# A change to a kernel

A Trainium2 kernel in raw Bass. Each change is traced through the code before it is run; then its result is given, and at the end why.

## The inputs

From the reference program:

~~~python
D_MODEL = 2048
BATCH = 1
SEQ = 256
DEPTH = 1
HEAD_DIM = 128
D_MIX = D_MODEL
N_MIX_HEADS = D_MIX // HEAD_DIM
N_GMLP_GROUPS = N_MIX_HEADS // 4
N_RET_HEADS = (N_MIX_HEADS - N_GMLP_GROUPS) // 2
N_MLA_HEADS = N_MIX_HEADS - N_GMLP_GROUPS - N_RET_HEADS
RET_WIDTH = N_RET_HEADS * HEAD_DIM
MLA_WIDTH = N_MLA_HEADS * HEAD_DIM
GMLP_WIDTH = N_GMLP_GROUPS * HEAD_DIM
Q_LORA_RANK = D_MODEL // 4
KV_LORA_RANK = 512
QK_NOPE_DIM = 128
QK_ROPE_DIM = 64
V_HEAD_DIM = HEAD_DIM
QK_HEAD_DIM = QK_NOPE_DIM + QK_ROPE_DIM
CHUNK = 128
BLOCK_Q = 128
D_FF = ((8 * D_MODEL // 3 + 255) // 256) * 256
ROPE_BASE = 10000.0
EPS = 1e-6
IN_SIZES = [RET_WIDTH, RET_WIDTH, RET_WIDTH, RET_WIDTH,
            Q_LORA_RANK, KV_LORA_RANK, QK_ROPE_DIM,
            GMLP_WIDTH, GMLP_WIDTH]
IN_SPLITS = [int(s) for s in np.cumsum(IN_SIZES)[:-1]]
D_IN = int(sum(IN_SIZES))
kernel_name = "hybrid_retention_mla_gmlp_swiglu"
_drawn_inputs = setup_inputs
def setup_inputs(seed: int = 0) -> dict:
    key = jax.random.key(seed)
    ks = jax.random.split(key, 20)
    f32 = jnp.float32
    def w(k, shape, fan_in):
        return jax.random.normal(k, shape, f32) * (fan_in ** -0.5)
    def gain(k, shape):
        return 1.0 + 0.02 * jax.random.normal(k, shape, f32)
    L = DEPTH
    tri = jnp.tril(jnp.ones((CHUNK, CHUNK), f32))
    w_s = jax.random.normal(ks[10], (L, N_GMLP_GROUPS, CHUNK, CHUNK), f32) * (CHUNK ** -0.5) * tri
    return {
        "x": jax.random.normal(ks[0], (BATCH, SEQ, D_MODEL), f32),
        "positions": jnp.broadcast_to(jnp.arange(SEQ, dtype=jnp.int32), (BATCH, SEQ)),
        "attn_norm": gain(ks[1], (L, D_MODEL)),
        "w_in": w(ks[2], (L, D_MODEL, D_IN), D_MODEL),
        "mla_q_norm": gain(ks[3], (L, Q_LORA_RANK)),
        "w_uq": w(ks[4], (L, Q_LORA_RANK, N_MLA_HEADS * QK_HEAD_DIM), Q_LORA_RANK),
        "mla_kv_norm": gain(ks[5], (L, KV_LORA_RANK)),
        "w_ukv": w(ks[6], (L, KV_LORA_RANK, N_MLA_HEADS * (QK_NOPE_DIM + V_HEAD_DIM)), KV_LORA_RANK),
        "gmlp_v_norm": gain(ks[7], (L, GMLP_WIDTH)),
        "gmlp_w_s": w_s,
        "gmlp_b_s": 1.0 + 0.02 * jax.random.normal(ks[11], (L, N_GMLP_GROUPS, CHUNK), f32),
        "mix_norm": gain(ks[12], (L, D_MIX)),
        "w_out": w(ks[13], (L, D_MIX, D_MODEL), D_MIX),
        "ffn_norm": gain(ks[14], (L, D_MODEL)),
        "w_gate": w(ks[15], (L, D_MODEL, D_FF), D_MODEL),
        "w_up": w(ks[16], (L, D_MODEL, D_FF), D_MODEL),
        "w_down": w(ks[17], (L, D_FF, D_MODEL), D_FF),
        "final_norm": gain(ks[18], (D_MODEL,)),
    }
def setup_inputs(seed=0):
    import zlib
    import numpy as np
    out = dict(_drawn_inputs(seed))
    spreads = {}
    factors = {'mla_q_norm': 6.444,
     'mla_kv_norm': 4.258,
     'gmlp_v_norm': 8.0,
     'gmlp_b_s': 8.0,
     'mix_norm': 4.099,
     'ffn_norm': 4.75,
     'final_norm': 2.828}
    for name, (base, spread) in spreads.items():
        noise = np.random.default_rng([zlib.crc32(name.encode()), seed]).standard_normal(out[name].shape)
        drawn = base * np.exp(spread * noise) if base else spread * noise
        out[name] = __import__('jax').numpy.asarray(drawn.astype(out[name].dtype))
    for name, factor in factors.items():
        out[name] = (out[name] * factor).astype(out[name].dtype)
    return out
~~~

## The kernel

This version passes the check below. Parts that the changes do not touch are left out, as marked.

~~~python
from contextlib import ExitStack
import numpy as np
import concourse.bass as bass
from concourse import mybir
F32 = mybir.dt.float32
F32R = mybir.dt.float32r
I32 = mybir.dt.int32
ACT = mybir.ActivationFunctionType
ALU = mybir.AluOpType
AX = mybir.AxisListType
P = 128
TOK = 2
D = 2048
KT = D // P
COLS = 512
KC = 4
RING = 4
AHEAD = 3
RH, MH, GH = 6, 6, 4
QK = 192
PE_W = 64
D_FF = 5632
FS = D_FF // COLS
HKT = D_FF // P
EPS = 1e-6
G_ATTN, G_Q, G_KV, G_MIX, G_FFN, G_BS, G_ROWS = 0, 16, 20, 24, 40, 56, 60
IN_ORDER = [list(range(8))] + [[5, 0, 6, 1, 7, 2, 3, 4]] * 2
IN_SUMS = (5, 6, 7)
NI = len(IN_SUMS)
FIRST = (1, 0, 3, 2)
# ... lines 31 to 36 left out
FB = KT // 2
DN0 = FF0 + FS * FB
N_CHUNKS = DN0 + HKT
SUMS = (0, 2, 4, 5)
NS = len(SUMS)
BY_DMA = 3
DQ = HKT // 2
DSUMS = ((0, 4, 7, 10, 13, 16), (0, 3, 6, 9, 11, 14, 16))
DSUM_AT = [DQ * h + q for h in range(2) for q in DSUMS[h]]
ACT_OUT = 768
C_BASE, GU_BASE, GV_BASE = 3072, 4160, 4672
C_W = [512, 288, 288]
OUT_ORDER = [(0, 0), (1, 0), (0, 1), (1, 1), (0, 2), (1, 2), (0, 3), (1, 3)] + [
    (s, g) for s in (2, 3) for g in range(4)]
READERS = {"rt": "a", "rs": "v", "ro": "a", "cq": "av", "ck": "av", "pt": "a",
           "ms": "v", "ptr": "a", "mo": "a", "gs": "v", "yt": "av", "xt2": "av", "xs2": "a"}
UNITS = {}
def in_sum(n):
    g, p = divmod(n, 8)
    return (g - 1) * NI + p // 2 if g and p < 5 and p % 2 == 0 else None
def put(step, *units):
    UNITS.setdefault(step, []).extend(units)
# ... lines 59 to 79 left out
XS_SPLIT = {59: 0, 60: 1, 63: 2, 64: 3}
MID = 51
ORDER = [u for s in sorted(UNITS) for u in UNITS[s]]
INDEX = {u: n for n, u in enumerate(ORDER)}
def ring(n):
    return n - sum(FF0 + BY_DMA + FB * i < n for i in range(1, FS))
def slot_user(n):
    r = ring(n) - RING
    return next(m for m in range(n) if ring(m) == r and not (FF0 + FB <= m < DN0 and (m - FF0) % FB == BY_DMA))
def read_by(engine, n):
    return sum(engine in READERS[u[0]] for u in ORDER[:n + 1])
def build(nc, t):
    with ExitStack() as ctx:
        base = (nc.sbuf_base + 31) // 32 * 32
        def at(name, offset, shape, dt=F32):
            return nc.alloc_sbuf_tensor_at(name, [P, *shape], dt, offset=base + offset)
        def sem(name):
            return ctx.enter_context(nc.semaphore(name))
        K = 1024
        raw = [at(f"raw{i}", 8 * K * i, [KC, COLS]) for i in range(RING)]
# ... lines 100 to 144 left out
        def qT(h):
            c = 1536 + (h % 3) * 256
            return z_ret[:, h // 3, c:c + 256]
# ... lines 148 to 171 left out
        SG = Z4 + 9 * K + 512
# ... lines 173 to 181 left out
        SM = H0 + 64 * K
# ... lines 183 to 186 left out
        S = at("stats", SM + 1664, [192])
# ... lines 188 to 190 left out
        def stat(n):
            nonlocal st
            st += n
            assert st <= 192
            return S[:, st - n:st]
        eps, pos_f = stat(1), stat(TOK)
        smax, nmax, psums, rinv = stat(2), stat(2), stat(2), stat(6)
        ss_x2, ss_x3 = stat(8), stat(8)
        class Norm:
            def __init__(self, name, n):
                self.ss, self.rms, self.r = stat(n), stat(n), stat(n)
                self.squared = sem(f"{name}_squared")
                self.summed = sem(f"{name}_summed")
                self.rooted = sem(f"{name}_rooted")
                self.ready = sem(f"{name}_rstd")
        nx, ncq, nck, nx2, nx3 = (Norm(n, TOK) for n in ("x", "cq", "ck", "x2", "x3"))
        nret, nmla = Norm("ret", TOK * RH), Norm("mla", TOK * MH)
        ngv = Norm("gv", TOK * GH)
        ngm = Norm("gm", TOK * GH)
        ps = ctx.enter_context(nc.psum_tensor("ps", [P, 8, 512], F32))
        bank = [ps[:, i, :] for i in range(8)]
        late_bank = [bank[3], bank[1]]
        def unit_bank(u):
            return bank[4 + INDEX[u] % 4]
        raw_in = [sem(f"raw_in{i}") for i in range(4)]
        half_in, warm_set = [sem(f"half_in{i}") for i in range(3)], sem("warm_set")
        block_in = sem("block_in")
        first_hi, first_lo, half_hi, half_lo = sem("first_hi"), sem("first_lo"), sem("half_hi"), sem("half_lo")
        xT_first = sem("xT_first")
# ... lines 220 to 245 left out
        res_step = sem("res_step")
        down_done = sem("down_done")
        proj_done, proj_free = sem("proj_done"), sem("proj_free")
        angles, sines, trig = sem("angles"), sem("sines"), sem("trig")
# ... lines 250 to 253 left out
        masked, exped, inverted = sem("masked"), sem("exped"), sem("inverted")
        ws_masked, gv_ready, gm_sum = sem("ws_masked"), sem("gv_ready"), sem("gm_sum")
        mla_ready, gm_ready = sem("mla_ready"), sem("gm_ready")
        gained, scaled_act, scaled_dve = sem("gained"), sem("scaled_act"), sem("scaled_dve")
        table_set, out_done = sem("table_set"), sem("out_done")
        ACC_C, ACC_G, ACC_O = 12, 18, 22
        DONE_C, DONE_G, DONE_O = 0, 3, 5
        x_v = t["x"].rearrange("b (t p) c -> p (b t) c", p=P)
        xT_v = t["xT"].rearrange("p (k n) -> p k n", k=KT)
        out_v = t["out"].rearrange("b (t p) c -> p (b t) c", p=P)
        w = {n: t[n].rearrange("l (k p) n -> p (l k) n", p=P)
             for n in ("w_in", "w_uq", "w_ukv", "w_out")}
        w_dn = t["w_dn"].rearrange("(a p) c -> p a c", p=P)
        w_i3 = t["w_i3"].rearrange("(a p) c -> p a c", p=P)
        w_gu = t["w_gu"].rearrange("(a p) c -> p a c", p=P)
        def width(n):
            if C0 <= n < UQ0:
                return C_W[(n - C0) // 4]
            return 384 if UQ0 <= n < UKV0 else COLS
        block = ctx.enter_context(nc.Block())
        @block.sync
        def _(sp):
            def load(n, slot, src):
                sp.wait_ge(chunk_used, n - (RING - 1))
                k, c = src.shape[1], src.shape[2]
                sp.dma_start(raw[slot][:, 0:k, 0:c], src).then_inc(raw_in[slot], 16)
            def load_rows(n, slot, src):
                sp.wait_ge(chunk_used, n - (RING - 1))
                sp.dma_start(raw[slot][:].rearrange("p a b -> p (a b)").unsqueeze(1), src).then_inc(raw_in[slot], 16)
            def load_x(k):
                sp.dma_start(xT_raw[:, 2 * k:2 * k + 2, :], xT_v[:, 2 * k:2 * k + 2, :]).then_inc(xT_in[k], 16)
            for n in range(3):
                load_x(n)
                if n == 0:
                    for j, landed in ((1, block_in), (0, half_in[0])):
                        sp.dma_start(raw[0][:, j:j + 1, :].rearrange("p a b -> p (a b)").unsqueeze(1),
                                     w_i3[:, 0:1, j * COLS:(j + 1) * COLS]).then_inc(landed, 16)
                for j, landed in ((0, half_in[n]), (2, raw_in[n])):
                    if n + j == 0:
                        continue
                    sp.dma_start(raw[n][:, j:j + 2, :].rearrange("p a b -> p (a b)").unsqueeze(1),
                                 w_i3[:, n:n + 1, j * COLS:(j + 2) * COLS]).then_inc(landed, 16)
            load_x(3)
            sp.dma_start(raw[3][:].rearrange("p a b -> p (a b)").unsqueeze(1), w_i3[:, 3:4, :]).then_inc(raw_in[3], 16)
            load_x(RING)
            for n in range(RING, C0):
                load_rows(n, n % 4, w_i3[:, n:n + 1, :])
                if n + 1 < FB:
                    load_x(n + 1)
                if n in (8, 9):
                    sp.dma_start(xin[:, n - 8, :], x_v[:, n - 8, :]).then_inc(x_in[n - 8], 16)
                if n == 11:
                    sp.dma_start(pos_i[:], t["positions"].rearrange("b (t p) -> p (b t)", p=P),
                                 allow_slow_non_contiguous=True).then_inc(pos_in, 16)
                    sp.dma_start(inv[:], t["inv"]).then_inc(consts_in, 16)
                if n == 17:
                    sp.dma_start(decay[:], t["decay"]).then_inc(decay_in, 16)
                if n == 13:
                    sp.dma_start(ident[:], t["ident"]).then_inc(ident_in, 16)
                    sp.dma_start(causal[:], t["causal"]).then_inc(causal_in, 16)
            for n in range(C0, UQ0):
                s, p = divmod(n - C0, 4)
                c = C_BASE + sum(C_W[:s])
                load(n, n % 4, w["w_in"][:, 4 * p:4 * p + 4, c:c + C_W[s]])
            for n in range(UQ0, UKV0):
                load(n, n % 4, w["w_uq"][:, :, (n - UQ0) * 384:(n - UQ0 + 1) * 384])
            for n in range(UKV0, G0):
                load(n, n % 4, w["w_ukv"][:, :, (n - UKV0) * 512:(n - UKV0 + 1) * 512])
            for n in range(G0, O0):
                s, p = divmod(n - G0, 4)
                c = (GV_BASE, GU_BASE)[s]
                load(n, n % 4, w["w_in"][:, 4 * p:4 * p + 4, c:c + COLS])
            for n in range(O0, FF0):
                s, g = OUT_ORDER[n - O0]
                load(n, n % 4, w["w_out"][:, 4 * g:4 * g + 4, s * COLS:(s + 1) * COLS])
            def load_ring(n, src):
                sp.wait_ge(chunk_used, slot_user(n) + 1)
                sp.dma_start(raw[ring(n) % 4][:].rearrange("p a b -> p (a b)").unsqueeze(1), src).then_inc(raw_in[ring(n) % 4], 16)
            def load_apart(i):
                if i == 1:
                    sp.wait_ge(x_kept, 16)
                    sp.wait_ge(unit_filled, len(ORDER))
                    sp.wait_ge(nx2.squared, 8)
                else:
                    sp.wait_ge(chunk_used, FF0 + FB * (i - 1) + BY_DMA + 1)
                sp.dma_start(d_raw[:].rearrange("p a b -> p (a b)").unsqueeze(1),
                             w_gu[:, FB * i + BY_DMA:FB * i + BY_DMA + 1, :]).then_inc(d_in, 16)
            for i in range(FS):
                for p in range(FB):
                    if i == 0 or p != BY_DMA:
                        load_ring(FF0 + FB * i + p, w_gu[:, FB * i + p:FB * i + p + 1, :])
                    if i == 0 and p == 3:
                        sp.wait_ge(acc_free, ACC_O + 8)
                        sp.dma_start(t["x_keep"], xin[:].rearrange("p a b -> p (a b)")).then_inc(x_kept, 16)
                    if p == FB - 1 and i + 1 < FS:
                        load_apart(i + 1)
            for m in range(HKT):
                load_ring(DN0 + m, w_dn[:, m:m + 1, :])
                if m in (6, 9):
                    b = (m - 6) // 3
                    sp.dma_start(xin[:, b, :], t["x_keep"][:, D * b:D * (b + 1)]).then_inc(x_back, 16)
                if m == 13:
                    sp.dma_start(fnorm[:], t["final_norm"].partition_broadcast(P)).then_inc(fnorm_in, 16)
            for b in range(TOK):
                sp.wait_ge(scaled_dve, b + 1)
                sp.dma_start(out_v[:, b, ACT_OUT:D], xin[:, b, ACT_OUT:D]).then_inc(out_done, 16)
            sp.wait_ge(out_done, 16 * 2 * TOK)
        @block.gpsimd
        def _(pool):
            step = 0
            def then(ins):
                nonlocal step
                step += 1
                ins.then_inc(pool_step, 1)
                pool.wait_ge(pool_step, step)
# ... lines 369 to 391 left out
            for dst, src in ((cos_r[:, :, 0:64], turns[:, :, 0:64]), (cos_r[:, :, 64:128], turns[:, :, 0:64]),
                             (cos_m[:, :, 0:32], turns[:, :, 64:96]), (cos_m[:, :, 32:64], turns[:, :, 64:96])):
                then(nc.gpsimd.tensor_scalar(dst, src, -2.0, 1.0, ALU.mult, ALU.add))
            pool.sem_inc(trig, 1)
            pool.wait_ge(ws_in, 16)
            nc.gpsimd.affine_select(out=wsT, in_=wsT, compare_op=ALU.is_ge, fill=0.0, base=0,
                                    pattern=[[0, GH], [1, P]], channel_multiplier=-1).then_inc(ws_masked, 1)
            for i in range(1, FS):
                pool.wait_ge(negated, i)
                pool.dma_start(d_lo[:].rearrange("p a b -> p (a b)"), w_gu[:, FB * i + BY_DMA, :],
                               accum_op=ALU.add).then_inc(lo_added, 16)
        @block.scalar
        def _(act):
            def high(n, k=KC, c=COLS):
                act.wait_ge(raw_in[n % 4], 16 * (n // 4 + 1))
                nc.scalar.activation(w_hi[n % 4][:, 0:k, 0:c], raw[n % 4][:, 0:k, 0:c], ACT.Copy).then_inc(hi_ready, 1)
            def unit(u):
                act.wait_ge(unit_filled, INDEX[u] + 1)
                return unit_bank(u)
            def split_hi(u, dst, gain):
                b, kt = unit(u), 2 * u[1]
                for k in (kt, kt + 1):
                    ins = nc.scalar.activation(dst[:, k, :], b[:, (k - kt) * 256:(k - kt + 1) * 256], ACT.Copy,
                                               scale=gcols[:, gain + k:gain + k + 1])
                ins.then_inc(unit_act, 1)
            def root(norm, n, width):
                act.wait_ge(norm.summed, n)
                nc.scalar.activation(norm.rms, norm.ss, ACT.Sqrt, bias=eps, scale=1.0 / width).then_inc(norm.rooted, 1)
            def sum_squares(norm, n, out, in_, accum):
                if n:
                    act.wait_ge(norm.summed, n)
                nc.scalar.activation(out, in_, ACT.Square, accum_out=accum).then_inc(norm.summed, 1)
            act.dma_start(gcols[:], t["gains"]).then_inc(gains_in, 16)
            act.wait_ge(eps_set, 1)
            nc.scalar.activation(nx.rms[:, 0:1], eps, ACT.Copy).then_inc(table_set, 1)
            def split_x_hi(k):
                act.wait_ge(xT_in[k], 16)
                for j in range(2):
                    kt = 2 * k + j
                    dst = xi[IN_SUMS.index(k)][:, 2 * j:2 * j + 2, :].rearrange("p a b -> p (a b)") if k in IN_SUMS else xT_hi[:, kt, :]
                    ins = nc.scalar.activation(dst, xT_raw[:, kt, :], ACT.Copy, scale=gcols[:, G_ATTN + kt:G_ATTN + kt + 1])
                    if k == 0 and j == 0:
                        ins.then_inc(xT_first, 1)
                if k in IN_SUMS:
                    s = IN_SUMS.index(k)
                    ins.then_inc(xi_filled, 1)
                    act.wait_ge(xi_filled, s + 1)
                    ins = nc.scalar.activation(xT_hi[:, 2 * k:2 * k + 2, :].rearrange("p a b -> p (a b)"),
                                               xi[s][:, 0:4, :].rearrange("p a b -> p (a b)"), ACT.Copy)
                ins.then_inc(xT_hi_made, 1)
            def x_sums_hi(s):
                act.wait_ge(xi_step, 3 * (s + 1))
                nc.scalar.activation(xi_hi[s][:], xi[s][:, 4:8, :], ACT.Copy).then_inc(xi_sums_hi, 1)
            def in_hi(n):
                slot, s = n % 4, in_sum(n)
                act.wait_ge(raw_in[slot], 16 * (n // 4 + 1))
                blocks = slice(0, 4) if s is None else slice(1, 4)
                nc.scalar.activation(w_hi[slot][:, blocks, :], raw[slot][:, blocks, :], ACT.Copy).then_inc(hi_ready, 1)
                if s is not None:
                    act.wait_ge(in_sum_step, 3 * (s + 1))
                    nc.scalar.activation(ti_hi[s % 2][:], ti_sum[s % 2][:], ACT.Copy).then_inc(in_tops_hi, 1)
            act.wait_ge(gains_in, 16)
            split_x_hi(0)
            for j, made in zip(FIRST, (first_hi, first_hi, first_hi, hi_ready)):
                act.wait_ge((half_in[0], block_in, raw_in[0], raw_in[0])[j], 16)
                nc.scalar.activation(w_hi[0][:, j, :], raw[0][:, j, :], ACT.Copy).then_inc(made, 1)
            for n in (1, 2):
                split_x_hi(n)
                for j, landed, made in ((0, half_in[n], half_hi), (2, raw_in[n], hi_ready)):
                    act.wait_ge(landed, 16)
                    nc.scalar.activation(w_hi[n][:, j:j + 2, :], raw[n][:, j:j + 2, :], ACT.Copy).then_inc(made, 1)
            def evacuate(n, count, dsts, func=ACT.Copy, scale=None, banks=0, out=acc_free):
                act.wait_ge(acc_done, count + 1)
                for b, dst in enumerate(dsts):
                    if b:
                        act.wait_ge(chunk_used, n + 1)
                    nc.scalar.activation(dst, bank[banks + b][:, 0:dst.shape[-1]], func, scale=scale[:, b:b + 1]).then_inc(out, 1)
# ... lines 469 to 473 left out
            def prep_next(n):
                if n < C0:
                    in_hi(n)
                else:
                    high(n, c=width(n))
            def evacuate_in(g, j):
                half, b = divmod(j, 2)
                c = 1024 * g + COLS * half
                if j < 3:
                    act.wait_ge(in_done, 3 * g + j + 1)
                else:
                    act.wait_ge(chunk_used, FB * (g + 1))
                scale = nx.r[:, b:b + 1] if g else 1.0
                nc.scalar.activation(z_ret[:, b, c:c + COLS], bank[j], ACT.Copy, scale=scale).then_inc(acc_free, 1)
            for n in range(FB - AHEAD, C0):
# ... lines 489 to 496 left out
                if p < FB - 1:
                    if n == 9:
                        for b in range(TOK):
                            act.wait_ge(x_in[b], 16)
                            sum_squares(nx, b, junk[:], xin[:, b, :], nx.ss[:, b:b + 1])
                    prep_next(n + AHEAD)
                    if n == 11:
# ... lines 504 to 517 left out
            for n in range(C0, UQ0):
# ... lines 519 to 552 left out
                if n == 33:
                    act.wait_ge(unit_act, read_by("a", INDEX[("ro", RH - 1)]))
                    nc.scalar.activation(sq_ret[:], y_ret, ACT.Square).then_inc(nret.squared, 1)
                if n == 35:
                    root(nret, 1, P)
# ... lines 558 to 597 left out
            def split_pair_hi(u, b):
                pair = u[1]
                for j in range(2):
                    k = 2 * pair + j
                    ins = nc.scalar.activation(xp_hi[pair][:, j, :], b[:, j * 256:(j + 1) * 256], ACT.Copy,
                                               scale=gcols[:, G_FFN + k:G_FFN + k + 1])
                ins.then_inc(unit_act, 1)
            def fill_sums(u, b):
                pair, s = u[1], SUMS.index(u[1])
                if s:
                    act.wait_ge(xs_made, s)
                for j, blocks in ((0, xf[:, 0:2, :]), (1, xf[:, 2:4, :])):
                    k = 2 * pair + j
                    ins = nc.scalar.activation(blocks, b[:, j * 256:(j + 1) * 256].rearrange("p (t c) -> p t c", t=2),
                                               ACT.Copy, scale=gcols[:, G_FFN + k:G_FFN + k + 1])
                    if j == 0:
                        ins.then_inc(xs_filled, 1)
                ins.then_inc(unit_act, 1)
            def prep_hi(i, q, parts="bt"):
# ... lines 617 to 620 left out
                if p not in SUMS:
                    nc.scalar.activation(w_hi[slot][:], raw[slot][:], ACT.Copy).then_inc(hi_ready, 1)
                    return
                s, done = SUMS.index(p), SUMS.index(p) + NS * (q // FB)
                if "b" in parts:
                    nc.scalar.activation(w_hi[slot][:, 1:4, :], raw[slot][:, 1:4, :], ACT.Copy).then_inc(hi_ready, 1)
                if "t" not in parts:
                    return
# ... lines 629 to 631 left out
            for n in range(G0, FF0):
# ... lines 633 to 671 left out
                if n == G0 + 4:
                    act.wait_ge(acc_free, ACC_G + 2)
                    nc.scalar.activation(sq_g[:], z_gv[:], ACT.Square).then_inc(ngv.squared, 1)
                    root(ngv, 1, P)
                if n == G0 + 7:
                    act.wait_ge(unit_act, read_by("a", INDEX[("mo", MH - 1)]))
                    nc.scalar.activation(sq_mla, y_mla[:], ACT.Square).then_inc(nmla.squared, 1)
                if n == O0 + 1:
                    act.wait_ge(gm_sum, GH)
                    nc.scalar.activation(sq_g[:], z_gu[:], ACT.Square).then_inc(ngm.squared, 1)
                    root(ngm, 1, P)
                if n in x2_step:
                    s = x2_step[n]
                    for b in range(TOK):
                        act.wait_ge(acc_free, ACC_O + 2 * s + b + 1)
                        if s + b:
                            act.wait_ge(nx2.squared, 2 * s + b)
                        nc.scalar.activation(sq_g[:, 0, :], xin[:, b, s * COLS:(s + 1) * COLS], ACT.Square,
                                             accum_out=ss_x2[:, b * 4 + s:b * 4 + s + 1]).then_inc(nx2.squared, 1)
            def keep_hidden(i, units=(0, 1)):
                for u in units:
                    act.wait_ge(turned, i * 2 + (u - 1))
                    nc.scalar.activation(hid[:, bass.ds(i * 4 + (2 * u - 4), 2), :].rearrange("p a b -> p (a b)"),
                                         bank[3], ACT.Copy).then_inc(hid_kept, 1)
            def down_sums_before(m):
                return sum(d < m for d in DSUM_AT)
            def down_hi(m, parts="bt"):
                r, q = ring(DN0 + m), m % DQ
                slot = r % 4
                if "b" in parts:
                    act.wait_ge(raw_in[slot], 16 * (r // 4 + 1))
                    blocks = slice(1, 4) if m in DSUM_AT else slice(0, 4)
                    nc.scalar.activation(w_hi[slot][:, blocks, :], raw[slot][:, blocks, :], ACT.Copy).then_inc(hi_ready, 1)
                    act.wait_ge(hid_kept, 2 * FS if q >= DQ - 2 else 2 * FS - 2)
                    nc.scalar.activation(xo_hi[m % 4][:, 0:4, :].rearrange("p a b -> p (a b)"),
# ... lines 707 to 713 left out
            def apart_hi(i):
                act.wait_ge(d_in, 16 * i)
                nc.scalar.activation(d_hi[:], d_raw[:], ACT.Copy).then_inc(d_hi_made, 1)
            def apart_negated(i):
                act.wait_ge(d_hi_made, i)
                nc.scalar.activation(d_lo[:], d_hi[:].bitcast(F32), ACT.Copy, scale=-1.0).then_inc(negated, 1)
# ... lines 720 to 767 left out
            ffn(FS - 1, last=True)
            nc.scalar.activation(nx3.rms[:, 0:1], eps, ACT.Sqrt).then_inc(table_set, 1)
            def square_bank(h, b, up):
                done = 4 * h + 2 * b + up
                if done == 3:
                    act.wait_ge(chunk_used, DN0 + DQ)
                else:
                    act.wait_ge(down_done, done + (1 if h == 0 else 0))
                if done >= 2:
                    act.wait_ge(nx3.squared, done - 1)
                c = 4 * b + 2 * h + up
                nc.scalar.activation(junk_f[:, done % 2, :], bank[2 * up + b], ACT.Square,
                                     accum_out=ss_x3[:, c:c + 1]).then_inc(nx3.squared, 1)
            for m in range(2 * DQ):
                h, q = divmod(m, DQ)
# ... lines 783 to 794 left out
            for b in range(TOK):
                for up in range(2):
                    square_bank(1, b, up)
                act.wait_ge(nx3.summed, b + 1)
                if b == 0:
                    act.wait_ge(table_set, 2)
                nc.scalar.activation(nx3.rms[:, b:b + 1], nx3.ss[:, b:b + 1], ACT.Sqrt, bias=eps,
                                     scale=1.0 / D).then_inc(nx3.rooted, 1)
                act.wait_ge(nx3.ready, b + 1)
                act.wait_ge(gained, 4 + 2 * b + 2)
                cols = xin[:, b, 0:ACT_OUT]
                nc.scalar.activation(cols, cols, ACT.Copy, scale=nx3.r[:, b:b + 1]).then_inc(scaled_act, 1)
                act.wait_ge(scaled_act, b + 1)
                act.dma_start(out_v[:, b, 0:ACT_OUT], cols).then_inc(out_done, 16)
        @block.vector
        def _(dve):
            step = 0
            def then(ins):
                nonlocal step
                step += 1
                ins.then_inc(dve_step, 1)
                dve.wait_ge(dve_step, step)
            def low(n, k=KC, c=COLS):
                dve.wait_ge(hi_ready, n + 1)
                nc.vector.tensor_tensor(w_lo[n % 4][:, 0:k, 0:c], raw[n % 4][:, 0:k, 0:c],
                                        w_hi[n % 4][:, 0:k, 0:c].bitcast(F32), ALU.subtract).then_inc(lo_ready, 1)
            def filled(u):
                dve.wait_ge(unit_filled, INDEX[u] + 1)
                return unit_bank(u)
            def split_lo(u, dst, hi, gain):
                b, kt = filled(u), 2 * u[1]
                dve.wait_ge(unit_act, read_by("a", INDEX[u]))
                for k in (kt, kt + 1):
                    ins = nc.vector.scalar_tensor_tensor(
                        out=dst[:, k, :], in0=b[:, (k - kt) * 256:(k - kt + 1) * 256],
                        scalar=gcols[:, gain + k:gain + k + 1], in1=hi[:, k, :].bitcast(F32),
                        op0=ALU.mult, op1=ALU.subtract)
                ins.then_inc(unit_dve, 1)
            def sum_heads(norm, squares_of, heads):
                dve.wait_ge(norm.squared, 1)
                nc.vector.tensor_reduce(norm.ss.rearrange("p (t h) -> p t h", t=TOK),
                                        squares_of.rearrange("p t (h d) -> p t h d", h=heads),
                                        AX.X, ALU.add).then_inc(norm.summed, 1)
            def invert(norm):
                dve.wait_ge(norm.rooted, 1)
                nc.vector.reciprocal(norm.r, norm.rms).then_inc(norm.ready, 1)
                dve.wait_ge(norm.ready, 1)
            def scale_heads(norm, y, heads):
                v = y.rearrange("p t (h d) -> p t h d", h=heads)
                r = norm.r.rearrange("p (t h) -> p t h", t=TOK).unsqueeze(3).to_broadcast([P, TOK, heads, P])
                return nc.vector.tensor_tensor(v, v, r, ALU.mult)
# ... lines 846 to 866 left out
            def x_sums(s):
                a = xi[s]
                dve.wait_ge(xi_filled, s + 1)
                nc.vector.tensor_tensor(a[:, 4:6, :], a[:, 0:4:3, :], a[:, 1:2, :].to_broadcast([P, 2, P]),
                                        ALU.subtract).then_inc(xi_step, 1)
                dve.wait_ge(xi_step, 3 * s + 1)
                nc.vector.tensor_tensor(a[:, 6, :], a[:, 5, :], a[:, 0, :], ALU.add).then_inc(xi_step, 1)
                dve.wait_ge(xi_step, 3 * s + 2)
                nc.vector.tensor_tensor(a[:, 7, :], a[:, 2, :], a[:, 6, :], ALU.subtract).then_inc(xi_step, 1)
            def x_sums_lo(s):
                dve.wait_ge(xi_sums_hi, s + 1)
                nc.vector.tensor_tensor(xi_lo[s][:], xi[s][:, 4:8, :], xi_hi[s][:].bitcast(F32),
                                        ALU.subtract).then_inc(xi_made, 1)
            def in_lo(n):
# ... lines 881 to 890 left out
                nc.vector.tensor_tensor(t_in[:, 0:2, :], raw[slot][:, 1:3, :],
                                        b12.unsqueeze(1).to_broadcast([P, 2, COLS]), ALU.add).then_inc(in_sum_step, 1)
                dve.wait_ge(in_sum_step, 3 * s + 1)
                nc.vector.tensor_tensor(t2, t1, b22, ALU.add).then_inc(in_sum_step, 1)
# ... lines 895 to 902 left out
            def in_mix_sums(g):
                u3_u4, v = mix_in[:, 1:3, :], mix_in[:, 3, :]
                dve.wait_ge(in_mix_first, g)
                dve.wait_ge(in_mix_done, 2 * g)
                nc.vector.tensor_tensor(v, mix_in[:, 0, :], bank[5], ALU.subtract).then_inc(in_mix_step, 1)
                dve.wait_ge(in_mix_step, 3 * g - 2)
                nc.vector.tensor_tensor(u3_u4, ps[:, 6:8, :], v.unsqueeze(1).to_broadcast([P, 2, COLS]),
                                        ALU.add).then_inc(in_mix_step, 1)
                dve.wait_ge(in_mix_step, 3 * g - 1)
                nc.vector.tensor_tensor(v, bank[7], mix_in[:, 1, :], ALU.add).then_inc(in_mix_step, 1)
            def in_mix_banks(g, half):
                if half == 0:
                    dve.wait_ge(in_part_done, g)
                else:
                    dve.wait_ge(chunk_used, FB * g + 6)
                    dve.wait_ge(in_mix_step, 3 * g)
                banks = ps[:, 2 * half:2 * half + 2, :]
                nc.vector.tensor_tensor(banks, banks, mix_in[:, 2 * half:2 * half + 2, :],
                                        ALU.subtract if half else ALU.add).then_inc(in_mixed, 1)
# ... lines 922 to 996 left out
            for n in range(UQ0, G0):
# ... lines 998 to 1006 left out
                else:
                    dve.wait_ge(proj_free, 6)
                    dve.wait_ge(kpe_put, 2)
                    for b in range(TOK):
                        for half, other in ((0, 32), (32, 0)):
                            nc.vector.tensor_tensor(pe_t[:, b, :, half:half + 32], pe[:, b, :, other:other + 32],
                                                    sin_m[:, b, half:half + 32].unsqueeze(1).to_broadcast([P, 8, 32]), ALU.mult).then_inc(dve_step, 1)
                            step += 1
                    dve.wait_ge(dve_step, step)
# ... lines 1016 to 1025 left out
            def split_pair_lo(u, b):
                pair = u[1]
                dve.wait_ge(unit_act, read_by("a", INDEX[u]))
                for j in range(2):
                    k = 2 * pair + j
                    ins = nc.vector.scalar_tensor_tensor(
                        out=xp_lo[pair][:, j, :], in0=b[:, j * 256:(j + 1) * 256],
                        scalar=gcols[:, G_FFN + k:G_FFN + k + 1], in1=xp_hi[pair][:, j, :].bitcast(F32),
                        op0=ALU.mult, op1=ALU.subtract)
                ins.then_inc(unit_dve, 1)
            def add_sums(u):
                s = SUMS.index(u[1])
                dve.wait_ge(unit_act, read_by("a", INDEX[u]))
                a21, a11, a12, a22 = (xf[:, j, :] for j in range(4))
                s1, n2, s3, s4 = (xf[:, j, :] for j in range(4, 8))
                nc.vector.tensor_tensor(s1, a22, a21, ALU.subtract).then_inc(xs_sum, 1)
                nc.vector.tensor_tensor(s3, a11, a21, ALU.subtract)
                dve.wait_ge(xs_sum, 3 * s + 1)
                nc.vector.tensor_tensor(n2, s1, a11, ALU.add).then_inc(xs_sum, 1)
                dve.wait_ge(xs_sum, 3 * s + 2)
                nc.vector.tensor_tensor(s4, a12, n2, ALU.subtract).then_inc(xs_sum, 1)
            def split_sums(s):
                dve.wait_ge(xs_hi, s + 1)
                nc.vector.tensor_tensor(xp_lo[SUMS[s]][:], xf[:, 1:8, :], xp_hi[SUMS[s]][:].bitcast(F32),
                                        ALU.subtract).then_inc(xs_made, 1)
            def prep_lo(i, q, parts="swl"):
# ... lines 1052 to 1061 left out
                if "s" in parts:
# ... lines 1063 to 1069 left out
                    nc.vector.tensor_tensor(t_sum[s][:, 0:2, :], raw[slot][:, 1:3, :],
                                            b12.unsqueeze(1).to_broadcast([P, 2, COLS]), ALU.add).then_inc(sum_step, 1)
                    dve.wait_ge(sum_step, i * (3 * NS) + (3 * done + 1))
                    nc.vector.tensor_tensor(t2, t1, b22, ALU.add).then_inc(sum_step, 1)
# ... lines 1074 to 1160 left out
            def mix_sums(i):
                u3_u4, v = mix[:, 1:3, :], mix[:, 3, :]
                dve.wait_ge(mix_first, i + 1)
                dve.wait_ge(mix_done, i * 2 + 2)
                nc.vector.tensor_tensor(v, mix[:, 0, :], bank[5], ALU.subtract).then_inc(mix_step, 1)
                dve.wait_ge(mix_step, i * 3 + 1)
                nc.vector.tensor_tensor(u3_u4, ps[:, 6:8, :], v.unsqueeze(1).to_broadcast([P, 2, COLS]),
                                        ALU.add).then_inc(mix_step, 1)
                dve.wait_ge(mix_step, i * 3 + 2)
                nc.vector.tensor_tensor(v, bank[7], mix[:, 1, :], ALU.add).then_inc(mix_step, 1)
            def mix_banks(i, half, used):
                if half == 0:
                    dve.wait_ge(part_done, i + 1)
                else:
                    dve.wait_ge(chunk_used, used)
                    dve.wait_ge(mix_step, i * 3 + 3)
                banks = ps[:, 2 * half:2 * half + 2, :]
                nc.vector.tensor_tensor(banks, banks, mix[:, 2 * half:2 * half + 2, :],
                                        ALU.subtract if half else ALU.add).then_inc(mixed, 1)
            def down_sums_before(m):
                return sum(d < m for d in DSUM_AT)
            def down_lo(m, parts="swl"):
                r, q = ring(DN0 + m), m % DQ
                slot = r % 4
                x = hid[:, 2 * q:2 * q + 2, :].rearrange("p a (t c) -> p (a t) c", t=TOK)
                sf = sf_later if m else sf_first
                if m not in DSUM_AT:
                    dve.wait_ge(hi_ready, r + 1)
                    nc.vector.tensor_tensor(w_lo[slot][:], raw[slot][:], w_hi[slot][:].bitcast(F32),
                                            ALU.subtract).then_inc(lo_ready, 1)
                    dve.wait_ge(xo_split, m + down_sums_before(m) + 1)
                    if m == 2:
                        dve.wait_ge(xo_made, 1)
                    nc.vector.tensor_tensor(xo_lo[m % 4][:, 0:4, :], x, xo_hi[m % 4][:, 0:4, :].bitcast(F32),
                                            ALU.subtract).then_inc(xo_made, 1)
                    return
                s = down_sums_before(m)
                t1, t3, t2, t4 = (t_sum[s % 2][:, j, :] for j in range(4))
                b12, b22, b21 = raw[slot][:, 0, :], raw[slot][:, 2, :], raw[slot][:, 3, :]
                before = 3 * (NS * FS + s)
                if "s" in parts:
                    dve.wait_ge(raw_in[slot], 16 * (r // 4 + 1))
                    if m == 0:
                        dve.wait_ge(chunk_used, DN0 - FB + SUMS[2] + 1)
                    nc.vector.tensor_tensor(t_sum[s % 2][:, 0:2, :], raw[slot][:, 1:3, :],
                                            b12.unsqueeze(1).to_broadcast([P, 2, COLS]), ALU.add).then_inc(sum_step, 1)
                    dve.wait_ge(sum_step, before + 1)
                    nc.vector.tensor_tensor(t2, t1, b22, ALU.add).then_inc(sum_step, 1)
                    dve.wait_ge(sum_step, before + 2)
                    nc.vector.tensor_tensor(t4, t2, b21, ALU.add).then_inc(sum_step, 1)
                    s3_s1, n2, s4 = sf[:, 0:2, :], sf[:, 2, :], sf[:, 3, :]
                    dve.wait_ge(hid_kept, 2 * FS - 2)
                    if s:
                        dve.wait_ge(xo_made, DSUM_AT[s - 1] + 1)
                    nc.vector.tensor_tensor(s3_s1, x[:, 0:4:3, :], x[:, 1:2, :].to_broadcast([P, 2, P]),
                                            ALU.subtract).then_inc(xo_step, 1)
                    dve.wait_ge(xo_step, 3 * s + 1)
                    nc.vector.tensor_tensor(n2, sf[:, 1, :], x[:, 0, :], ALU.add).then_inc(xo_step, 1)
                    dve.wait_ge(xo_step, 3 * s + 2)
                    nc.vector.tensor_tensor(s4, x[:, 2, :], n2, ALU.subtract).then_inc(xo_step, 1)
                if "w" in parts:
                    dve.wait_ge(sum_step, before + 3)
                    dve.wait_ge(hi_ready, r + 1)
                    nc.vector.tensor_tensor(w_lo[slot][:, 1:4, :], raw[slot][:, 1:4, :], w_hi[slot][:, 1:4, :].bitcast(F32),
                                            ALU.subtract)
                    dve.wait_ge(xo_split, m + s + 1)
                    nc.vector.tensor_tensor(xo_lo[m % 4][:, 0:4, :], x, xo_hi[m % 4][:, 0:4, :].bitcast(F32), ALU.subtract)
                if "l" not in parts:
                    return
                dve.wait_ge(tops_hi, NS * FS + s + 1)
                nc.vector.tensor_tensor(t_lo[s % 2][:], t_sum[s % 2][:], t_hi[s % 2][:].bitcast(F32),
                                        ALU.subtract).then_inc(lo_ready, 1)
                dve.wait_ge(xo_split, m + s + 2)
                nc.vector.tensor_tensor(xo_lo[m % 4][:, 4:8, :], sf[:], xo_hi[m % 4][:, 4:8, :].bitcast(F32),
                                        ALU.subtract).then_inc(xo_made, 1)
            def ffn(i, first=False, last=False):
                if first:
# ... lines 1238 to 1241 left out
                    prep_lo(i, 3)
                    dve.wait_ge(nx2.squared, 8)
                    nc.vector.tensor_reduce(nx2.ss, ss_x2.rearrange("p (t s) -> p t s", t=TOK), AX.X,
                                            ALU.add).then_inc(nx2.summed, 1)
                    invert(nx2)
                else:
# ... lines 1248 to 1273 left out
                ffn(i)
            ffn(FS - 1, last=True)
            def residual(h, half):
                i, col = FS + h, 1024 * h + COLS * half
                if half == 0:
                    dve.wait_ge(mix_step, 3 * i + 3)
                    dve.wait_ge(x_back, 32)
                parts = mix[:, 2 * half:2 * half + 2, :]
                nc.vector.tensor_tensor(parts, parts, xin[:, :, col:col + COLS],
                                        ALU.subtract if half else ALU.add).then_inc(res_step, 1)
                dve.wait_ge(res_step, 2 * h + half + 1)
            def gain_bank(h, b, up):
                col = 1024 * h + COLS * up
                nc.vector.tensor_tensor(xin[:, b, col:col + COLS], bank[2 * up + b], fnorm[:, col:col + COLS],
                                        ALU.mult).then_inc(gained, 1)
            for m in range(2 * DQ):
                h, q = divmod(m, DQ)
                if q == DSUMS[h][-1]:
                    mix_sums(FS + h)
                    residual(h, 0)
                    mix_banks(FS + h, 0, None)
                    residual(h, 1)
                    mix_banks(FS + h, 1, DN0 + m + 2)
                if m == DQ - 1:
                    dve.wait_ge(fnorm_in, 16)
                    for b in range(TOK):
                        for up in range(2):
                            dve.wait_ge(nx3.squared, 2 * b + up + 1)
                            gain_bank(0, b, up)
                if m + AHEAD < 2 * DQ:
                    down_lo(m + AHEAD)
            for b in range(TOK):
                for up in range(2):
                    dve.wait_ge(nx3.squared, 4 + 2 * b + up + 1)
                    if up:
                        nc.vector.tensor_reduce(nx3.ss[:, b:b + 1], ss_x3[:, 4 * b:4 * b + 4], AX.X,
                                                ALU.add).then_inc(nx3.summed, 1)
                    gain_bank(1, b, up)
                dve.wait_ge(nx3.rooted, b + 1)
                nc.vector.reciprocal(nx3.r[:, b:b + 1], nx3.rms[:, b:b + 1]).then_inc(nx3.ready, 1)
                dve.wait_ge(nx3.ready, b + 1)
                dve.wait_ge(gained, 4 + 2 * b + 2)
                cols = xin[:, b, ACT_OUT:D]
                nc.vector.tensor_scalar(cols, cols, nx3.r[:, b:b + 1], None, ALU.mult).then_inc(scaled_dve, 1)
        @block.tensor
        def _(pe_):
            def product(out, hi, lo, w_h, w_l, start, stop):
                nc.tensor.matmul(out, hi, w_h, start=start, stop=False)
                nc.tensor.matmul(out, hi, w_l, start=False, stop=False)
                return nc.tensor.matmul(out, lo, w_h, start=False, stop=stop)
            def rows(n, b, src_hi, src_lo, kts, banks, start, stop, width=COLS, first=0):
                cols = slice(b * P, (b + 1) * P)
                for j, k in enumerate(kts):
                    mm = product(bank[banks + b][:, 0:width], src_hi[:, k, cols], src_lo[:, k, cols],
                                 w_hi[n % 4][:, first + j, 0:width], w_lo[n % 4][:, first + j, 0:width],
                                 start and j == 0, stop and j == len(kts) - 1)
                return mm
            def chunk(n, src_hi, src_lo, kts, banks, start, stop, width=COLS, free=None, i=0, body=0, done=None):
                pe_.wait_ge(lo_ready, i * body + (n + 1))
                for b in range(TOK):
                    if start and free is not None:
                        pe_.wait_ge(free[0], free[1] + b)
                    mm = rows(n, b, src_hi, src_lo, kts, banks, start, stop, width)
                    if b == 0 and stop:
                        mm.then_inc(done or acc_done, 1)
                    if b == 0 and n == MID:
                        run_units(n)
                mm.then_inc(chunk_used, 1)
            def begin(u):
                prev = INDEX[u] - 4
                if prev >= 0:
                    for engine, counter in (("a", unit_act), ("v", unit_dve)):
                        if read_by(engine, prev):
                            pe_.wait_ge(counter, read_by(engine, prev))
                return unit_bank(u)
            def after(counter, engine, u):
                pe_.wait_ge(counter, read_by(engine, INDEX[u]))
            def turn(out, in_):
                return nc.tensor.transpose(out, in_, ident[:])
            def turn_tiles(b, src, kt):
                for k in range(2):
                    for tb in range(TOK):
                        mm = turn(b[:, k * 256 + tb * P:k * 256 + (tb + 1) * P], src[:, tb, (kt + k) * P:(kt + k + 1) * P])
                return mm
# ... lines 1358 to 1429 left out
            def turn_x2(b, u):
                if u[0] == "xt2":
                    return turn_tiles(b, xin, 2 * u[1])
                for j, (k, tb) in enumerate(((0, 1), (0, 0), (1, 0), (1, 1))):
                    kt = 2 * u[1] + k
                    mm = turn(b[:, j * P:(j + 1) * P], xin[:, tb, kt * P:(kt + 1) * P])
                return mm
            def run_units(step):
                for u in UNITS.get(step, []):
                    run_unit(u)
            def keep_warm(count):
                for _ in range(count):
                    nc.tensor.matmul(bank[4][:], warm[:, 0:P], warm[:], start=True, stop=True)
            pe_.wait_ge(warm_set, 1)
            keep_warm(11)
            def group(out, x_hi, x_lo, w_h, w_l, start, stop, resumed=False):
                n = 3 * len(x_hi)
                for j in range(len(x_hi)):
                    for m, (x, wt) in enumerate(((x_hi[j], w_h[j]), (x_hi[j], w_l[j]), (x_lo[j], w_h[j]))):
                        mm = nc.tensor.matmul(out, x, wt, start=start and j + m == 0, stop=stop and 3 * j + m == n - 1,
                                              skip_group_check=resumed)
                return mm
            def in_side(n, b, half, kts, start=False, stop=False, resumed=False):
                slot, pair, toks = n % 4, IN_ORDER[n // FB][n % FB], slice(b * P, (b + 1) * P)
                blocks = [2 * j + 1 - half for j in kts]
                return group(bank[2 * half + b], [xT_hi[:, 2 * pair + j, toks] for j in kts],
                             [xT_lo[:, 2 * pair + j, toks] for j in kts], [w_hi[slot][:, j, :] for j in blocks],
                             [w_lo[slot][:, j, :] for j in blocks], start, stop, resumed)
# ... lines 1458 to 1591 left out
            def hidden_turn(i, u):
                if u == 0:
                    pe_.wait_ge(hid_made, i * 2)
                else:
                    pe_.wait_ge(hid_kept, i * 2 - 1)
                turn_tiles(bank[3], gate, 2 * u).then_inc(turned, 1)
            def late_units():
                pe_.wait_ge(acc_free, ACC_O + 8)
                for j, u in enumerate(UNITS[FF0]):
                    turn_x2(late_bank[j], u).then_inc(unit_filled, 1)
# ... lines 1602 to 1661 left out
            def ffn(i, first=False):
                for p in range(FB):
                    if p == BY_DMA and not first:
                        pe_.wait_ge(lo_added, 16 * i)
                    else:
                        pe_.wait_ge(lo_ready, ring(FF0 + FB * i + p) + 1)
                    if p in SUMS:
                        sums_chunk(i, p, first)
                    else:
                        plain_chunk(i, p, first)
                    if p == 0 and not first:
                        hidden_turn(i, 0)
# ... lines 1674 to 1676 left out
            def down_sums_before(m):
                return sum(d < m for d in DSUM_AT)
            def down_ready(m):
                pe_.wait_ge(lo_ready, ring(DN0 + m) + 1)
                pe_.wait_ge(xo_made, m + 1)
# ... lines 1682 to 1708 left out
            def down_plain(m, sides, stop=False):
                h, q = divmod(m, DQ)
                slot, x_hi, x_lo = ring(DN0 + m) % 4, xo_hi[m % 4], xo_lo[m % 4]
                for b, up in sides:
                    cols = (1, 3) if not up else (0, 2)
                    mm = group(bank[2 * up + b], [x_hi[:, 2 * j + b, :] for j in range(2)],
                               [x_lo[:, 2 * j + b, :] for j in range(2)], [w_hi[slot][:, j, :] for j in cols],
                               [w_lo[slot][:, j, :] for j in cols], q == 1 and b + up == 2,
                               stop or q == DSUMS[h][-1] + 1, resumed=q > DSUMS[h][-1] + 1)
                return mm
            by_half, by_token = ((0, 0), (1, 0), (0, 1), (1, 1)), ((0, 0), (0, 1), (1, 0), (1, 1))
            for m in range(2 * DQ - 3):
# ... lines 1721 to 1745 left out
                elif q == DQ - 1:
                    for side in by_token[:3]:
                        down_plain(m, (side,), stop=True).then_inc(down_done, 1)
                    down_plain(m, by_token[3:], stop=True).then_inc(chunk_used, 1)
                else:
# ... lines 1751 to 1756 left out
            for side in by_token[:3]:
                down_plain(last[2], (side,), stop=True).then_inc(down_done, 1)
            for m in last[:2]:
                down_plain(m, by_token[3:])
            down_plain(last[2], by_token[3:], stop=True).then_inc(down_done, 1)
def consts():
    inv = np.concatenate([1.0 / 10000.0 ** (np.arange(0, d, 2, dtype=np.float64) / d) for d in (P, PE_W)])
# ... lines 1764 to 1774 left out
    }
def gate_up_blocks(gate, up):
    halves = [np.asarray(m)[0].reshape(FB, 2, P, FS, COLS) for m in (up, gate)]
    return np.stack(halves, 4).transpose(3, 0, 2, 1, 4, 5).reshape(FS * FB * P, 4 * COLS)
def half_blocks(w):
    v = np.asarray(w)[0].reshape(DQ, 2, P, 2, 2, COLS)
    return v[..., ::-1, :].transpose(3, 0, 2, 1, 4, 5).reshape(2 * DQ * P, 4 * COLS)
def in_blocks(w):
    v = np.asarray(w)[0][:, :C_BASE].reshape(FB, 2, P, 3, 2, COLS)[..., ::-1, :].transpose(3, 0, 2, 1, 4, 5)
    return np.stack([v[g, IN_ORDER[g]] for g in range(3)]).reshape(3 * FB * P, 4 * COLS)
_INS = ["x", "positions", "w_in", "w_uq", "w_ukv", "gmlp_v_norm", "w_out", "final_norm"]
_GAINS = ["attn_norm", "mla_q_norm", "mla_kv_norm", "mix_norm", "ffn_norm", "gmlp_b_s"]
def kernel(**inputs):
# ... lines 1788 to 1800 left out
    for name, a in [(n, inputs[n]) for n in _INS] + list(laid.items()) + list(consts().items()):
        a = np.ascontiguousarray(a)
        arrays[f"in_{name}"] = a
        t[name] = nc.dram_tensor(f"in_{name}", a.shape, mybir.dt.from_np(a.dtype), kind="ExternalInput").ap()
    t["x_keep"] = nc.dram_tensor("x_keep", (P, TOK * D), F32, kind="Internal").ap()
    t["out"] = nc.dram_tensor("out_0", (1, TOK * P, D), F32, kind="ExternalOutput").ap()
# ... lines 1807 to 1810 left out
~~~

## The check

Each version is built for the chip and then run in the instruction-level simulator with its race detector on. The run must end, and the outputs must be finite and agree with the reference within bounds. A version can fail by a data race, a semaphore race, a deadlock, NaN or inf, wrong values, a read of memory that it has not written, or a refusal by the build. The simulator fills memory that was never written with NaN and refuses most reads of bytes that still belong to an earlier tile.

## Change 1, to the kernel above

~~~diff
--- before.py
+++ after.py
@@ -1304,11 +1304,11 @@
                     down_lo(m + AHEAD)
             for b in range(TOK):
                 for up in range(2):
-                    dve.wait_ge(nx3.squared, 4 + 2 * b + up + 1)
-                    if up:
-                        nc.vector.tensor_reduce(nx3.ss[:, b:b + 1], ss_x3[:, 4 * b:4 * b + 4], AX.X,
-                                                ALU.add).then_inc(nx3.summed, 1)
+                    dve.wait_ge(down_done, 4 + 2 * b + up)
                     gain_bank(1, b, up)
+                dve.wait_ge(nx3.squared, 4 + 2 * b + 2)
+                nc.vector.tensor_reduce(nx3.ss[:, b:b + 1], ss_x3[:, 4 * b:4 * b + 4], AX.X,
+                                        ALU.add).then_inc(nx3.summed, 1)
                 dve.wait_ge(nx3.rooted, b + 1)
                 nc.vector.reciprocal(nx3.r[:, b:b + 1], nx3.rms[:, b:b + 1]).then_inc(nx3.ready, 1)
                 dve.wait_ge(nx3.ready, b + 1)
~~~

### Trace

1. The single hunk changes the vector engine's final loop over `b` and `up`.
   - The wait before `gain_bank(1, b, up)` changes from `nx3.squared >= 4+2b+up+1` to `down_done >= 4+2b+up`.
   - The `tensor_reduce` of `ss_x3[:, 4b:4b+4]` into `nx3.ss[:, b]` moves after both `gain_bank` calls, behind a new wait `nx3.squared >= 4+2b+2`.
   - Touched: `bank[2*up+b]` (banks 0 to 3), `xin`, `fnorm`, `ss_x3`, `nx3.ss`, and the semaphores `down_done`, `nx3.squared`, `nx3.summed`, `gained`.

2. Counting `down_done` on the tensor engine, with `by_token = ((0,0),(0,1),(1,0),(1,1))`.
   - DQ = 22, and the loop runs m = 0..40, so `q == DQ - 1` occurs once, at m = 21.
   - There `by_token[:3]` gives increments 1, 2, 3, and the fourth side increments `chunk_used`.
   - The tail gives three more through `down_plain(last[2], (side,), stop=True).then_inc(down_done, 1)` and one final increment.
   - The values are 4 for (0,0), bank 0; 5 for (0,1), bank 2; 6 for (1,0), bank 1; 7 for (1,1), bank 3.
   - Parts of this loop are left out. The count agrees with `square_bank`, which waits `down_done >= done + 0` for h = 1, with done = 4..7.

3. Does the new wait order `gain_bank` after the matmuls? The waits are 4, 5, 6, 7 for (b,up) = (0,0), (0,1), (1,0), (1,1), reading banks 0, 2, 1, 3. These equal the values in step 2. Each increment sits on the last matmul into that bank, and the Trainium skill's PSUM page ("PSUM — Partial Sum Buffer") states that matmuls complete in program order. TensorE write against VectorE read is closed, and all four values are reachable.

4. The scalar engine reads the same banks in the tail: `square_bank(1, b, up)` does `act.wait_ge(down_done, done)` and then `activation(junk_f[...], bank[2*up+b], ACT.Square, accum_out=ss_x3[:, c])`, incrementing `nx3.squared`. Before the change, the vector engine waited for `nx3.squared >= 5+2b+up`, the increment of that very Square, so its read of the bank followed the scalar read. What orders the two reads now?

5. Trip b = 0, up = 0.
   - ScalarE waits `down_done >= 4` and `nx3.squared >= 3`, which was met in the h = 0 phase. It then reads bank 0, all 128 partitions, 512 columns.
   - VectorE waits `down_done >= 4` only, then runs `tensor_tensor(xin[:, 0, 1024:1536], bank[0], fnorm[...])`.
   - Its earlier waits on `nx3.squared` reach at most 4, at `m == DQ - 1`, and cover the h = 0 squares only.
   - In the printed lines ScalarE does not wait on `gained` until after its Sqrt.
   - Lines 783 to 794 of the scalar loop are left out. They precede this tail, and `gained >= 5` needed `nx3.squared >= 5` in the passing version, so they cannot wait on it.
   - The same increment releases both engines onto bank 0, with no semaphore between them in either direction.

6. Is read against read a fault? The same PSUM page counts two engines on one bank and quadrant at once as a collision, ScalarE read with VectorE read included, with wrong data for colliding readers. The removed wait was what separated them, so bank 0 is an unordered cross-engine bank conflict.

7. The remaining trips.
   - (0,1): bank 2, both engines on `down_done >= 5`. ScalarE also waits `squared >= 4`, which says nothing of VectorE. Unordered again.
   - (1,0): bank 1. VectorE has waited `squared >= 6`, which covers done = 4 and 5 only. The Square with done = 6 follows ScalarE's `act.wait_ge(gained, 6)`, which covers only the b = 0 gains. Unordered.
   - (1,1): bank 3, both on 7, with the same gap.

8. The moved reduce reads columns 4b..4b+3, where c = 4b+2h+up. For b = 0 the writers are done = 0, 1, 4, 5, and the wait is `squared >= 6`. For b = 1 they are done = 2, 3, 6, 7, and the wait is 8. The old wait at up = 1 was also 4+2b+2, so `ss_x3` stays ordered.

9. Is there a cycle? The chain runs: squares 4 and 5, reduce, `summed` 1, Sqrt, `rooted` 1, reciprocal, `ready` 1, with `gained` reaching 6 before the reduce. For b = 1 the values are `squared` 8, `summed` 2, `gained` 8. Each wait has a producer that does not depend on it. Operands are unchanged, with one PSUM input per `tensor_tensor`, and no space is added.

10. Weighing: TensorE ordering, `ss_x3` and progress all hold. The fault is ScalarE and VectorE reading one PSUM bank with nothing ordering them, missing on every schedule, first at bank 0 when `down_done` reaches 4. The open doubt is whether the detector reports a read-read conflict. The forecast is a data race in the form of a PSUM bank conflict.

Verdict before the run: it fails with a data race (chance of passing: 17 in 100).

### Result

The version failed with a data race.

~~~text
PsumBankConflict: PSUM bank conflict (core 0): Activation READ(ps) and the earlier DVE READ(ps) both use PSUM bank 0, partitions 0-31, and nothing orders them: the earlier instruction is DVE instruction #858 and engine Activation is only synchronized with DVE instructions through #857.
Prior Instruction I-3732 : DVE TensorTensor wait:S[down_done]>=4 out=[dt.float32@xin_67_set+1024:[[4096, 128], [1, 512]]] in=[dt.float32@ps_set:[[4096, 128], [1, 512]], dt.float32@fnorm_153_set+1024:[[2048, 128], [1, 512]]] op=AluOpType.mult  update:S[gained]++1
Current Instruction I-1856 : ACT Activation wait:S[x3_squared]>=3 out=[dt.float32@junk_f_154_set:[[1024, 128], [1, 512]], dt.float32@stats_159_set+25:[[192, 128], [1, 1]]] in=[dt.float32@ps_set:[[4096, 128], [1, 512]], 0, 1, 0] func=ActivationFunctionType.Square  update:S[x3_squared]++1
~~~

## Trying a fix

Steps 4 to 7 found this: DVE #858, released by down_done>=4, and the Activation Square both read bank 0, and Activation is synchronized only through #857. Making each tail Square wait for its bank's `gained` supplies the order and keeps the early gains.

~~~diff
--- before.py
+++ after.py
@@ -795,4 +795,5 @@
             for b in range(TOK):
                 for up in range(2):
+                    act.wait_ge(gained, 4 + 2 * b + up + 1)
                     square_bank(1, b, up)
                 act.wait_ge(nx3.summed, b + 1)
~~~

The four h = 0 gains leave `gained` at 4, so counts 5 to 8 mark reads of banks 0, 2, 1, 3, matching the Squares. The new risk is a cycle. Gains for b = 0 need only `down_done`; those for b = 1 follow `ready` 1, which rests on Squares already released. No cycle appears, and the reduce still waits for 6 or 8 squares. Left-out lines leave a small doubt. Chance of passing: 93 in 100.

The patched version passed the check.

The patch cures the fault: the run confirms that each tail Square now follows the gain on its own bank, with no cycle (it was not run on a chip). All of the change's lines stay. Given up is the Square's freedom to start before VectorE's gain on its bank: for b = 1 it also waits behind VectorE's `tensor_scalar` for b = 0, which precedes the gain. The h = 0 pairs needed no mending, since their gains already wait for `nx3.squared`.

## Why change 1 failed

The rule comes from the Trainium skill, page "PSUM — Partial Sum Buffer": two engines on one bank and 32-partition quadrant at once collide, reads against reads included. Before the change, `dve.wait_ge(nx3.squared, 4 + 2 * b + up + 1)` put each gain after the Square of its bank. On a chip an overlap raises `PSUM_COLLISION` and readers mostly get wrong data (not run for this kernel).

The trace in hindsight. The forecast was right. Steps 5 and 6 decided it, naming the reported pair and bank 0. The waits 4, 5, 6, 7 on banks 0, 2, 1, 3 and the reduce waits 6 and 8 recount correctly. Step 2 rested partly on left-out tensor lines, checked against `square_bank`; step 5 argued about left-out scalar lines, and the message agrees that nothing there orders the pair. The doubt in step 10 is settled: the detector reports a read against a read. The gaps of step 7 on banks 2, 1 and 3 were not reported, the message naming only bank 0; the patched version closes them with waits on `gained` at 6, 7 and 8.

To carry over. When a wait before a PSUM read is moved from another reader's semaphore to the producer's, list every engine that reads that bank and check that a semaphore still orders the readers against each other, since ScalarE and VectorE reads of one bank and quadrant collide when they overlap in time.
